# A change to a kernel

A Trainium2 kernel in raw Bass. Each change is traced through the code before it is run; then its result is given, and at the end why.

## The inputs

From the reference program:

~~~python
D_MODEL = 1024
BATCH = 1
SEQ = 2048
DEPTH = 2
A_EXPAND = 2
A_WIDTH = A_EXPAND * D_MODEL
A_GROUPS = 8
A_GROUP_DIM = A_WIDTH // A_GROUPS
CHUNK = 128
HEAD_DIM = 64
Q_HEADS = D_MODEL // HEAD_DIM
KV_HEADS = 2
Q_PER_KV = Q_HEADS // KV_HEADS
WINDOW = 128
ROPE_THETA = 10000.0
EPS = 1e-6
kernel_name = "yoco_gmlp_swa_sink_hybrid"
_drawn_inputs = setup_inputs
def setup_inputs(seed: int = 0) -> dict:
    key = jax.random.key(seed)
    ks = jax.random.split(key, 24)
    na = DEPTH // 2
    nb = DEPTH - na
    D = D_MODEL
    f32 = jnp.float32
    nrm = lambda k, shape, s: jax.random.normal(k, shape, f32) * s
    x = nrm(ks[0], (BATCH, SEQ, D), 1.0)
    c = nrm(ks[1], (BATCH, D), 1.0)
    positions = jnp.broadcast_to(jnp.arange(SEQ, dtype=jnp.int32)[None, :], (BATCH, SEQ))
    return {
        "x": x,
        "c": c,
        "positions": positions,
        "a_norm": 1.0 + nrm(ks[2], (na, D), 0.02),
        "a_ada_w": nrm(ks[3], (na, D, 3 * D), 0.5 * D ** -0.5),
        "a_ada_b": nrm(ks[4], (na, 3 * D), 0.01),
        "a_w_in": nrm(ks[5], (na, D, 3 * A_WIDTH), D ** -0.5),
        "a_ln_g": 1.0 + nrm(ks[6], (na, A_WIDTH), 0.02),
        "a_ln_b": nrm(ks[7], (na, A_WIDTH), 0.02),
        "a_w_s": nrm(ks[8], (na, A_GROUPS, CHUNK, CHUNK), CHUNK ** -0.5),
        "a_b_s": 1.0 + nrm(ks[9], (na, A_GROUPS, CHUNK), 0.02),
        "a_w_out": nrm(ks[10], (na, A_WIDTH, D), A_WIDTH ** -0.5),
        "kv_norm": 1.0 + nrm(ks[11], (D,), 0.02),
        "w_kv": nrm(ks[12], (D, 2 * KV_HEADS * HEAD_DIM), D ** -0.5),
        "b_norm": 1.0 + nrm(ks[13], (nb, D), 0.02),
        "b_ada_w": nrm(ks[14], (nb, D, 3 * D), 0.5 * D ** -0.5),
        "b_ada_b": nrm(ks[15], (nb, 3 * D), 0.01),
        "b_w_in": nrm(ks[16], (nb, D, 2 * Q_HEADS * HEAD_DIM), D ** -0.5),
        "b_sinks": nrm(ks[17], (nb, Q_HEADS), 0.5),
        "b_w_out": nrm(ks[18], (nb, Q_HEADS * HEAD_DIM, D), (Q_HEADS * HEAD_DIM) ** -0.5),
        "final_norm": 1.0 + nrm(ks[19], (D,), 0.02),
    }
def setup_inputs(seed=0):
    import zlib
    import numpy as np
    out = dict(_drawn_inputs(seed))
    spreads = {}
    factors = {'a_norm': 8.0,
     'a_ada_b': 8.0,
     'a_ln_g': 25.585,
     'a_ln_b': 24.779,
     'a_b_s': 8.0,
     'kv_norm': 25.763,
     'b_norm': 25.378,
     'b_ada_b': 8.0,
     'b_sinks': 64.0,
     'final_norm': 7.924}
    for name, (base, spread) in spreads.items():
        noise = np.random.default_rng([zlib.crc32(name.encode()), seed]).standard_normal(out[name].shape)
        drawn = base * np.exp(spread * noise) if base else spread * noise
        out[name] = __import__('jax').numpy.asarray(drawn.astype(out[name].dtype))
    for name, factor in factors.items():
        out[name] = (out[name] * factor).astype(out[name].dtype)
    return out
~~~

## The kernel

This version passes the check below. Parts that the changes do not touch are left out, as marked.

~~~python
import concourse.bass as bass
from concourse import mybir
from contextlib import ExitStack
F32 = mybir.dt.float32
F32R = mybir.dt.float32r
I32 = mybir.dt.int32
U32 = mybir.dt.uint32
ALU = mybir.AluOpType
ACT = mybir.ActivationFunctionType
AXIS_X = mybir.AxisListType.X
P = 128
D = 1024
SEQ = 2048
WIDTH = 2 * D
KT = D // P
T = 512
NG = SEQ // T
NC = T // P
GROUPS = 8
GD = WIDTH // GROUPS
FT = WIDTH // P
HEAD = 64
HEADS = D // HEAD
KVH = 2
# ... lines 25 to 33 left out
PI_BELOW = 3.1415925
UNITS = 44
PIECES = 8 * UNITS
U_V, U_UZ, U_AO, U_Q, U_Z, U_BO = 0, 8, 24, 32, 36, 40
STEPS = 16
# ... lines 39 to 51 stand in the diff
    return kv, block, 4 * (2 * kv + st % 2)
def yoco_kernel(nc, x, c, positions, a_norm, a_ada_w, a_ada_b, a_w_in, a_ln_g, a_ln_b, a_w_s, a_b_s,
                a_w_out, kv_norm, w_kv, b_norm, b_ada_w, b_ada_b, b_w_in, b_sinks, b_w_out,
                final_norm, out):
    ctx = ExitStack()
    with ctx:
        base = (nc.sbuf_base + 63) // 64 * 64
        ctx.enter_context(nc.sbuf_tensor("arena", [P, (nc.sbuf_bytes_remaining - 256) // 4], F32))
        limit = nc.sbuf_top
        here = [base]
        K = 1024
# ... lines 63 to 66 left out
        def place(name, at, shape, dt):
            return nc.alloc_sbuf_tensor_at(name, [P] + shape, dt, offset=at)
        raw_at, whi_at, late_at = region(16 * K), region(16 * K), region(16 * K)
        h0_at, r1_at, r2_at, vy_at, x1_at = (region(16 * K), region(32 * K), region(32 * K),
# ... lines 71 to 90 left out
        cc = place("cc", gt + 14 * K, [2, P], F32)
        wsg = place("wsg", gt + 15 * K, [P], F32)
        adw = place("adw", r2_at, [4, D], F32)
        acc = place("acc", late_at, [D], F32)
        tabi = place("tabi", r2_at, [NG, T], I32)
        tabo = place("tabo", late_at, [2, 2, T], F32)
        tab = place("tab", late_at + 8 * K, [3, T], F32)
        vy = place("vy", vy_at, [GROUPS * 2 * T], F32)
        rows = place("rows", vy_at, [P], F32)
        wsn = place("wsn", vy_at + 4 * K, [GROUPS, P], F32)
        xt = place("xt", vy_at, [KT, T], F32)
        ob = place("ob", vy_at, [KT, T], F32)
        fn = place("fn", late_at, [D], F32)
        bt = place("bt", late_at + 4 * K, [2, 512], F32)
        hfx = place("hfx", late_at + 8 * K, [2, T], F32)
        junk = place("junk", late_at + 12 * K, [D], F32)
        xn = place("xn", vyh_at, [2, D], F32)
        xs = place("xs", r1_at, [NC, D], F32)
        cs = place("cs", vyh_at, [2, T], F32)
# ... lines 110 to 113 left out
        x1 = place("x1", x1_at, [NC, D], F32)
        ks = place("ks", region(10 * K), [KVH, 2, 5 * P], F32R)
        vst = place("vst", region(5 * K), [5, KVH, P], F32R)
        dst = place("dst", region(4 * K), [NC, KVH, P], F32R)
        vf = place("vf", region(2560), [5, P], F32)
        wst = place("wst", region(4 * K), [GROUPS, P], F32)
        rs = place("rs", region(4 * K), [GROUPS * P], F32)
        bsh = place("bsh", region(4 * K), [GROUPS * P], F32)
        gate_a = place("gate_a", region(4 * K), [D], F32)
        gate_b = place("gate_b", region(4 * K), [D], F32)
        ident = place("ident", region(512), [P], F32)
        ot_at = region(1024)
        ot = place("ot", ot_at, [2, P], F32)
        ones = place("ones", ot_at, [P], F32)
# ... lines 128 to 131 left out
        vec = place("vec", region(ROWS * 4), [ROWS], F32)
# ... lines 133 to 138 left out
        sinks, nsinks = small("sinks", HEADS), small("nsinks", HEADS)
        sc = small("sc", KT)
        sct = small("sct", KT)
        ga, sa, gb, sb_ = small("ga", KT), small("sa", KT), small("gb", KT), small("sb", KT)
# ... lines 143 to 157 left out
        ps = ctx.enter_context(nc.psum_tensor("ps", [P, 4096], F32))
        def bank(b, n=512, at=0):
            return ps[:, 512 * b + at:512 * b + at + n]
        tables = nc.dram_tensor("rope_tables", [NG, P, 2, T], F32).ap()
        per = {}
        def sem(name, per_group=0):
            s = ctx.enter_context(nc.semaphore(name))
            per[name] = per_group
            return s
        def at(name, i, k):
            return per[name] * i + k
# ... lines 169 to 175 stand in the diff
        piece_done, kv_full = sem("piece_done", PIECES), sem("kv_full", 4)
        pe_pro, ada_mm = sem("pe_pro"), sem("ada_mm")
        xt_full = sem("xt_full", 8)
# ... lines 179 to 183 left out
        act_pro = sem("act_pro")
        x_sq, h_hi = sem("x_sq", 1), sem("h_hi", 8)
        v_gelu, u_gelu, z_tanh, y_hi = sem("v_gelu", 16), sem("u_gelu", 16), sem("z_tanh", 16), sem("y_hi", 16)
# ... lines 187 to 196 left out
        pool_pro, pool_mask = sem("pool_pro"), sem("pool_mask")
        x_rstd, v_rstd, x1_rstd, x2_rstd = sem("x_rstd", 1), sem("v_rstd", 1), sem("x1_rstd", 4), sem("x2_rstd", 4)
        p_norm, pt_masked = sem("p_norm", 16), sem("pt_masked", 16)
        dve_pro, ada_used = sem("dve_pro"), sem("ada_used")
# ... lines 201 to 212 left out
        tab_ready, sign_done, ga_done, rs_done = (sem("tab_ready"), sem("sign_done"), sem("ga_done"),
                                                  sem("rs_done"))
# ... lines 215 to 219 left out
        def repeat(eng, n, first, body):
            if first:
                body(0, True)
                with eng.Fori(1, n) as j:
                    body(j, False)
            else:
                with eng.Fori(0, n) as j:
                    body(j, False)
        def pieces(i, unit, k):
# ... lines 229 to 234 stand in the diff
        def _(sp):
            wa = a_w_in[0].rearrange("(k p) n -> p k n", p=P)
            wo = a_w_out[0].rearrange("(k p) n -> p k n", p=P)
# ... lines 238 to 240 left out
            def unit(i, half, p, srcs, dsts=None, after_last=False):
                for hh in range(2):
                    if not (isinstance(i, int) and isinstance(half, int) and i == 0 and half == 0):
                        if after_last:
                            done = 2 + 2 * max(LAST.index((p, cnk)) for cnk in range(NC))
                            sp.wait_ge(piece_done, pieces(i, U_AO + 6, done))
                        else:
                            sp.wait_ge(piece_done, pieces(i, 2 * half + p - 2, 4 + 4 * hh if p == 0 else 8))
                    there = raw[p][:, 2 * hh:2 * hh + 2]
                    for src, dst in zip(srcs(2 * hh), dsts(there) if dsts else (there,)):
                        sp.dma_start(dst, src).then_inc(raw_in[2 * p + hh], 16)
# ... lines 252 to 270 stand in the diff
                    for ku in range(2):
                        if isinstance(j, int) and j == 0:
                            continue
                        unit(i, U_V // 2 + j, ku,
                             lambda kt: [wa[:, 4 * ku + kt:4 * ku + kt + 2, bass.ds(WIDTH + 512 * j, 512)]])
                if first:
                    for j in range(4):
                        v_slab(j)
                        ada_piece(2 + j)
                else:
                    with sp.Fori(1, 4) as j:
                        v_slab(j)
                if first:
                    sp.wait_ge(ada_used, 6 * KT)
                    sp.dma_start(tabi[:], positions.rearrange("o (n t) -> o n t", n=NG).broadcast_to([P, NG, T])) \
                        .then_inc(pos_in, 16)
                if not first:
                    sp.wait_ge(y_out, at("y_out", i, 0))
                sp.dma_start(x1[:], x[0, bass.ds(T * i, T), :].rearrange("(c p) d -> p c d", p=P)) \
                    .then_inc(x1_in, 16)
                with sp.Fori(0, GROUPS) as g:
                    for ku in range(2):
                        unit(i, U_UZ // 2 + g, ku,
                             lambda kt: [wa[:, 4 * ku + kt:4 * ku + kt + 2, bass.ds(part + GD * g, GD)]
                                         for part in (0, 2 * WIDTH)],
                             lambda there: (there[:, :, 0:GD], there[:, :, GD:2 * GD]))
                def a_out_units(k):
                    for n in range(2):
                        unit(i, U_AO // 2 + k, n,
                             lambda kt: [wo[:, bass.ds(4 * k + kt, 2), 512 * n:512 * n + 512]])
                a_out_units(0)
                sp.wait_ge(piece_done, pieces(i, U_UZ + 15, 8))
                sp.dma_start(kv_raw[:], wkv).then_inc(kv_in, 16)
                with sp.Fori(1, 4) as k:
                    a_out_units(k)
                def b_units(s, after_last):
                    for ku in range(2):
                        unit(i, U_Q // 2 + s, ku,
                             lambda kt: [wb[:, 4 * ku + kt:4 * ku + kt + 2, bass.ds(512 * s, 512)]], after_last=after_last)
                b_units(0, True)
                sp.wait_ge(t1_full, at("t1_full", i, 8))
                if first:
                    for k in range(2):
                        sp.wait_ge(tab_out[k], 16 * NG // 2)
                sp.dma_start(cs[:], tables[bass.ds(i, 1)].rearrange("o p a t -> (o p) a t")).then_inc(cs_in, 16)
                with sp.Fori(1, 4) as s:
                    b_units(s, False)
                for k in range(2):
# ... lines 319 to 321 left out
                    if k == 0:
# ... lines 323 to 329 left out
                        if not first:
                            sp.wait_ge(final, at("final", i, 0))
# ... lines 332 to 343 left out
            sp.wait_ge(y_out, 64 * NG)
        @block.gpsimd
        def _(pool):
# ... lines 347 to 354 left out
            for q in range(4):
                rows32 = slice(32 * q, 32 * q + 32)
                pool.drain()
                g.memset(sign[rows32], -1.0 if q % 2 == 0 else 1.0)
# ... lines 359 to 367 stand in the diff
            g.affine_select(out=keep[:], in_=keep[:], compare_op=ALU.is_ge, fill=0.0, base=0,
                            pattern=[[1, P]], channel_multiplier=-1)
            g.affine_select(out=prev[:], in_=prev[:], compare_op=ALU.is_gt, fill=0.0, base=0,
                            pattern=[[1, P]], channel_multiplier=-1)
            g.affine_select(out=bias0[:], in_=bias0[:], compare_op=ALU.is_ge, fill=BIG, base=0,
                            pattern=[[-1, P]], channel_multiplier=1)
# ... lines 374 to 382 stand in the diff
                    pool.wait_ge(w_hi, at("w_hi", i, 2 * (2 * half + p) + hh + 1))
                    g.tensor_tensor(wlo[p][:, rows_], raw[p][:, rows_], whi[p][:, rows_].bitcast(F32),
                                    ALU.subtract).then_inc(w_lo, 1)
            def rstd(dst, src, tmp, signal):
                pool.nop(nofuse=True)
                g.tensor_scalar(tmp, src, 1.0 / D, EPS, ALU.mult, ALU.add)
                pool.drain()
                g.tensor_tensor(dst, tmp, mhalf[:, 0:tmp.shape[1]], ALU.pow).then_inc(signal, 1)
# ... lines 391 to 399 stand in the diff
                    lo(i, j, 0)
                    lo(i, j, 1)
                pool.wait_ge(v_mean, at("v_mean", i, 1))
                pool.nop(nofuse=True)
                g.tensor_scalar(v_tmp[:], mv[:, :, 1], 1.0, EPS, ALU.mult, ALU.add)
# ... lines 405 to 424 left out
                for st in range(STEPS + 2):
                    if st >= 2:
# ... lines 427 to 430 left out
                        g.tensor_tensor(pt[:, k % 2, 2:4].rearrange("p a (h q) -> p (a h) q", h=4),
                                        pt[:, k % 2, 0:2].bitcast(F32).rearrange("p a (h q) -> p (a h) q", h=4),
                                        keep[:, None, :].broadcast_to([P, 8, P]), ALU.mult).then_inc(pt_masked, 1)
# ... lines 434 to 456 left out
                    rstd(r2[:, cnk:cnk + 1], ssq2[:, cnk:cnk + 1], r2t[:, cnk:cnk + 1], x2_rstd)
            groups(pool, group)
# ... lines 459 to 478 stand in the diff
                    arrived = raw_in[2 * p + hh]
                    act.wait_ge(arrived, at(arrived_name(p, hh), i, 16 * (half + 1 + extra)))
# ... lines 481 to 485 left out
            def x_squares(n):
                for cnk in range(NC):
                    act.drain()
                    if cnk == 0:
                        act.wait_ge(x_in, at("x_in", n, 16))
                    last = squares(xs, ssq, cnk)
                last.then_inc(x_sq, 1)
            def h_round(n):
                for kt in range(KT):
                    act.wait_ge(xt_full, at("xt_full", n, kt + 1))
                    if kt >= 2:
                        act.wait_ge(h_lo, at("h_lo", n, kt - 1))
                    for dst_ in (hfx[:, kt % 2, :], h_tile(kt, 0)):
# ... lines 499 to 509 stand in the diff
                if n >= 2:
                    act.wait_ge(roped, at("roped", i, n - 1))
                for q in range(4):
                    o = 32 * (q ^ 1)
                    last = s.activation(zb[32 * q:32 * q + 32, 2 * (n % 2), :], ps[o:o + 32, 512 * b:512 * b + 512],
                                        ACT.Copy)
                last.then_inc(swapped, 1)
# ... lines 517 to 525 left out
            def z_act(i, n):
# ... lines 527 to 531 left out
                s.activation(zb[:, n % 4, :], bank(n % 4), ACT.Tanh, scale=0.5).then_inc(zb_tanh, 1)
# ... lines 533 to 536 left out
            def group(i):
                first = isinstance(i, int)
                def v_slab(j, extra=0):
                    hi(i, j + 1, 0, extra=extra)
                    for cnk in range(NC):
                        act.wait_ge(piece_done, pieces(i, U_V + 2 * j + 1, 2 * cnk + 2))
                        dst = vy[:, bass.ds(2048 * j, 2048)].rearrange("p (g c n) -> p g c n", g=2, c=NC)
                        s.activation(dst[:, :, cnk, :], bank(4 + cnk).rearrange("p (g n) -> p g n", g=2),
                                     ACT.Gelu_apprx_tanh).then_inc(v_gelu, 1)
                    hi(i, j + 1, 1, extra=extra)
                if first:
                    for j in range(4):
                        v_slab(j, 1 if j == 3 else 0)
                else:
                    with act.Fori(0, 3) as j:
                        v_slab(j)
                    v_slab(3, 1)
                def uz_slab(g, peeled, units=True):
                    if units:
# ... lines 556 to 558 left out
                    for ft in range(2):
                        act.wait_ge(piece_done, pieces(i, U_UZ + 2 * g + 1, 2 * ft + 2))
                        s.activation(gu[:, ft, :], bank(ft), ACT.Gelu_apprx_tanh).then_inc(u_gelu, 1)
                    for ft in range(2):
                        act.wait_ge(piece_done, pieces(i, U_UZ + 2 * g + 1, 2 * ft + 6))
                        s.activation(wz[:, ft, :], bank(2 + ft), ACT.Tanh, scale=0.5).then_inc(z_tanh, 1)
# ... lines 565 to 604 left out
                def x1_squares(cnk):
                    act.drain()
                    act.wait_ge(x1_ready, at("x1_ready", i, cnk + 1))
                    squares(x1, ssq1, cnk).then_inc(x1_sq, 1)
# ... lines 609 to 617 left out
                def copy_kv(cnk):
                    act.wait_ge(kv_full, at("kv_full", i, cnk + 1))
                    s.activation(kf[:, cnk, :], bank(cnk, P), ACT.Copy)
                    s.activation(vf[:, cnk + 1, :], bank(cnk, P, P), ACT.Copy).then_inc(kv_copied, 1)
# ... lines 622 to 646 left out
                s.activation(ks[64:P, 1, 0, P:5 * P], zb[64:P, 1, :], ACT.Copy).then_inc(k_hi, 1)
# ... lines 648 to 715 left out
                for cnk in range(NC):
                    act.drain()
                    act.wait_ge(x2_ready, at("x2_ready", i, cnk + 1))
                    squares(x1, ssq2, cnk).then_inc(x2_sq, 1)
                for cnk in range(NC):
                    act.wait_ge(final, at("final", i, cnk + 1))
                    act.dma_start(out[0, bass.ds(T * i + P * cnk, P), :], x1[:, cnk, :]).then_inc(y_out, 16)
            groups(act, group)
        @block.vector
        def _(dve):
# ... lines 726 to 728 left out
            dve.wait_ge(pe_pro, 1)
            v.tensor_copy(vec[:], bank(0, ROWS)).then_inc(dve_pro, 1)
# ... lines 731 to 733 left out
            dve.wait_ge(act_pro, 1)
# ... lines 735 to 737 left out
            def ada_sum(piece):
                for kt in range(KT):
                    n = KT * piece + kt
                    dve.drain()
                    dve.wait_ge(ada_in[n % 4], 16 * (n // 4 + 1))
                    if kt == 0:
                        if piece >= 1:
                            dve.wait_ge(ada_mm, piece)
                        v.tensor_scalar(acc[:], adw[:, n % 4, :], sc[:, 0:1], None, ALU.mult) \
                            .then_inc(ada_used, 1)
                    else:
                        v.scalar_tensor_tensor(acc[:], adw[:, n % 4, :], sc[:, kt:kt + 1], acc[:],
                                               ALU.mult, ALU.add).then_inc(ada_used, 1)
            def ada_columns(b, col, row_bias, row_norm, g_dst, s_dst):
                v.tensor_tensor(s_dst, bank(b, KT, col), cols(row_bias, KT), ALU.add)
                v.tensor_tensor(g_dst, bank(b, KT, col + KT), cols(row_bias + KT, KT), ALU.add)
                dve.drain()
                v.scalar_tensor_tensor(g_dst, g_dst, 1.0, cols(row_norm, KT), ALU.add, ALU.mult)
                dve.drain()
            def x_scale(n):
                dve.wait_ge(x_rstd, at("x_rstd", n, 1))
                for cnk in range(NC):
                    last = v.tensor_scalar(xs[:, cnk, :], xs[:, cnk, :], x_rs[:, cnk:cnk + 1], None, ALU.mult)
                last.then_inc(x_norm, 1)
            def h_stage(n, kts=range(KT)):
                for kt in kts:
                    dve.wait_ge(h_hi, at("h_hi", n, kt + 1))
                    v.tensor_tensor(h_tile(kt, 1), hfx[:, kt % 2, :], h_tile(kt, 0).bitcast(F32), ALU.subtract) \
                        .then_inc(h_lo, 1)
            ada_sum(0)
            x_scale(0)
            ada_sum(1)
            dve.wait_ge(ada_mm, 2)
# ... lines 771 to 784 stand in the diff
                v.tensor_scalar(tab[:, 0, :], tabi[:, j, :], freq[:], None, ALU.mult)
                if j >= 2:
                    dve.wait_ge(tab_out[j % 2], 16)
                    dve.nop(nofuse=True)
                for m, turn in ((0, 0.25), (1, 0.0)):
# ... lines 790 to 804 left out
                    last = v.tensor_scalar(tabo[:, j % 2, m, :], tab[:, 2, :], -PI_BELOW, None, ALU.max)
                last.then_inc(tab_ready, 1)
# ... lines 807 to 811 left out
            def rope(i, n, b):
# ... lines 813 to 815 left out
                v.tensor_tensor(whole, bank(b), cs[:, 0, :], ALU.mult).then_inc(rope_read, 1)
                v.tensor_tensor(other, other, cs[:, 1, :], ALU.mult)
                dve.drain()
                v.tensor_tensor(whole, whole, other, ALU.add).then_inc(roped, 1)
# ... lines 820 to 829 left out
            def z_gate(i, n):
                dve.wait_ge(zb_tanh, at("zb_tanh", i, n + 1))
                v.scalar_tensor_tensor(zb[:, n % 4, :], zb[:, n % 4, :], 1.0, bank(n % 4),
                                       ALU.add, ALU.mult).then_inc(zb_used, 1)
# ... lines 834 to 841 left out
            def group(i):
                first = isinstance(i, int)
                def v_stats(j):
                    for cnk in range(NC):
                        dve.wait_ge(v_gelu, at("v_gelu", i, 4 * j + cnk + 1))
# ... lines 847 to 861 stand in the diff
                    dve.wait_ge(piece_done, pieces(i, 0, 0))
                    dve.nop(nofuse=True)
                dve.drain()
                for cnk in range(NC):
                    last = v.bn_aggr(mv[:, cnk, :], stats[:, cnk].rearrange("p j s -> p (j s)"))
                last.then_inc(v_mean, 1)
# ... lines 868 to 871 left out
                def uz_group(g, peeled):
# ... lines 873 to 879 left out
                    for cnk in range(NC):
                        last = v.tensor_scalar(vs[:, cnk, :], vy[:, bass.ds(1024 * g + GD * cnk, GD)],
                                               v_rs[:, cnk:cnk + 1], v_nm[:, cnk:cnk + 1], ALU.mult, ALU.add)
                    last.then_inc(vs_ready, 1)
# ... lines 884 to 890 left out
                    for ft in range(2):
                        dve.wait_ge(mix_full, at("mix_full", i, 2 * g + ft + 1))
                        v.scalar_tensor_tensor(gu[:, ft, :].rearrange("p (c t) -> p c t", c=NC),
# ... lines 894 to 896 left out
                                               ALU.mult, ALU.add).then_inc(mix_used, 1)
                    dve.drain()
                    v.tensor_tensor(vy[:, bass.ds(1024 * g, 1024)].rearrange("p (f t) -> p f t", f=2),
                                    wz[:], gu[:], ALU.mult).then_inc(y_done, 1)
# ... lines 901 to 923 left out
                def residual(n, cnk, ready, gate, tmp, done, signal):
# ... lines 925 to 930 left out
                    ins = v.tensor_tensor(x1[:, cnk, 512 * n:512 * n + 512], x1[:, cnk, 512 * n:512 * n + 512],
                                          tmp, ALU.add)
                    if signal is not None:
# ... lines 934 to 940 stand in the diff
                v.tensor_copy(vst[:, 0], vst[:, 4].bitcast(F32))
                v.tensor_copy(vf[:, 0, :], vf[:, 4, :]).then_inc(shifted, 1)
                def complete(k):
                    n, cnk = LAST[k]
                    residual(n, cnk, pieces(i, U_AO + 6, 2 * k + 2), gate_a, bt[:, k % 2, :], None,
# ... lines 946 to 975 left out
                def hb_whole(kt):
                    dve.drain()
                    v.tensor_scalar(zb[:, kt % 2, :], xt[:, kt, :], gb[:, kt:kt + 1], sb_[:, kt:kt + 1],
                                    ALU.mult, ALU.add).then_inc(hb_f, 1)
# ... lines 980 to 1001 left out
                v.tensor_tensor(df[:], vf[:, 1:5, :], vf[:, 0:4, :], ALU.subtract).then_inc(d_f, 1)
# ... lines 1003 to 1011 left out
                for st in range(STEPS + 3):
# ... lines 1013 to 1042 left out
                    if st >= 3:
# ... lines 1044 to 1048 left out
                        v.tensor_tensor(ob[64:P, f0:f0 + 2, P * blk:P * blk + P], high[:, :, 1, :], ot[64:P],
                                        ALU.add).then_inc(o_done, 1)
# ... lines 1051 to 1064 left out
                if first:
                    x_scale(1)
                else:
                    with dve.If(i < NG - 1):
                        x_scale(i + 1)
# ... lines 1070 to 1081 stand in the diff
                    v.scalar_tensor_tensor(x1[:, cnk, :], x1[:, cnk, :], r2[:, cnk:cnk + 1], fn[:],
                                           ALU.mult, ALU.mult).then_inc(final, 1)
            groups(dve, group)
        @block.tensor
        def _(pe):
            t_ = nc.tensor
            def split3(dst, stat, mov, start, stop):
                t_.matmul(dst, stat[0], mov[0], start=start, stop=False)
# ... lines 1090 to 1096 stand in the diff
                for m in range(KT):
# ... lines 1098 to 1107 stand in the diff
                for kt in kts:
                    if kt >= 4:
                        pe.wait_ge(h_hi, at("h_hi", n, kt - 3))
                    for cnk in range(NC):
                        last = t_.transpose(bank(kt % 4, P, P * cnk), xs[:, cnk, P * kt:P * kt + P], ident[:])
                    last.then_inc(xt_full, 1)
            ada_columns(0, 7, P)
# ... lines 1115 to 1131 stand in the diff
                first = isinstance(i, int)
                def half_pieces(unit, piece, before=None, parity=None, ks=range(8)):
                    for k in ks:
# ... lines 1135 to 1139 left out
                        for m in range(2):
                            last = piece(j, 2 * hh + m)
                        last.then_inc(piece_done, 1)
                def v_slab(j):
                    for ku in range(2):
                        pe.wait_ge(h_lo, at("h_lo", i, 4 * ku + 4))
                        def bank_read(cnk):
                            if ku > 0:
                                return
                            if not (isinstance(j, int) and j == 0):
                                pe.wait_ge(v_gelu, at("v_gelu", i, 4 * j + cnk - 3))
                            elif not first:
                                pe.wait_ge(bo_read, at("bo_read", i, cnk - 3))
                        def piece(cnk, k):
                            kt = 4 * ku + k
                            tok = slice(P * cnk, P * cnk + P)
                            return split3(bank(4 + cnk), (h_tile(kt, 0)[:, tok], h_tile(kt, 1)[:, tok]),
                                          (whi[ku][:, k, :], wlo[ku][:, k, :]), kt == 0, kt == KT - 1)
# ... lines 1158 to 1171 stand in the diff
                        v_slab(j)
                pe.wait_ge(v_gelu, at("v_gelu", i, 16))
                pe.nop(nofuse=True)
                def feature_piece(ku, act_of, banks=0):
                    def piece(j, k):
# ... lines 1177 to 1184 left out
                def uz_slab(g, peeled):
# ... lines 1186 to 1195 left out
                    for ft in range(2):
                        if not peeled:
                            pe.wait_ge(mix_used, at("mix_used", i, 2 * g - 1 + ft))
                        for cnk in range(NC):
                            last = t_.matmul(bank(4 + ft, P, P * cnk), vs[:, cnk, P * ft:P * ft + P], wsg[:],
                                             start=True, stop=True)
                        last.then_inc(mix_full, 1)
# ... lines 1203 to 1205 left out
                def y_piece(ku, n):
                    def piece(cnk, k):
# ... lines 1208 to 1220 left out
                def a_out_end(k_):
                    n, cnk = LAST[k_]
                    for k in range(4):
                        if cnk == 0 and k % 2 == 0:
                            weights(i, U_AO + 6 + n, k // 2)
                        last = y_piece(3, n)(cnk, k)
                        if k % 2 == 1:
                            last.then_inc(piece_done, 1)
                def x1_transposes(cnk):
                    pe.wait_ge(x1_norm, at("x1_norm", i, cnk + 1))
                    for hh in range(2):
                        for k in range(4):
                            last = t_.transpose(bank(4 * hh + cnk, P, P * k),
                                                xn[:, cnk % 2, 512 * hh + P * k:512 * hh + P * k + P], ident[:])
                        last.then_inc(t1_full, 1)
                def kv_chunk(cnk):
# ... lines 1237 to 1240 left out
                    for kt in range(KT):
                        last = split3(bank(cnk, 256), (kvn[:, cnk, kt, 0, :], kvn[:, cnk, kt, 1, :]),
                                      (kv_hi[:, kt, :], kv_lo[:, kt, :]), kt == 0, kt == KT - 1)
                    last.then_inc(kv_full, 1)
# ... lines 1245 to 1264 left out
                for cnk in range(NC):
                    last = k_transpose(cnk)
                last.then_inc(kt_full, 1)
# ... lines 1268 to 1270 left out
                def filler(f):
                    unit = U_Q + 2 + f // 8
                    ku = unit % 2
                    def bank_read(j):
                        if unit == 34:
                            q_read(j)
                        elif unit == 36:
                            q_read(4 + j)
                        elif unit == 38:
                            pe.wait_ge(zb_used, at("zb_used", i, 1 + j))
                    half_pieces(unit, feature_piece(ku, hb_of), bank_read, ku, (f % 8,))
                def logits(st):
# ... lines 1283 to 1288 left out
                    for h in range(4):
# ... lines 1290 to 1292 left out
                        last = t_.matmul(dst_, q, ks[:, kv, 1, P * blk:P * blk + 2 * P], start=False, stop=True)
                    last.then_inc(s_full, 1)
                def p_transposes(k):
# ... lines 1296 to 1298 left out
                    for h in range(4):
                        last = t_.transpose(bank(6, P, P * h), pp[:, k % 2, h, :], ident[:])
                    last.then_inc(pt_full, 1)
                def values(k):
# ... lines 1303 to 1308 left out
                    p4 = pt[:, k % 2]
                    t_.matmul(bank(7), vst[:, blk, kv, :], p4[:, 0, :], start=True, stop=False)
# ... lines 1311 to 1318 stand in the diff
                        values(st - 3)
                    filler(f + 1)
                    if st >= 1:
                        p_transposes(st - 1)
                    for k in range(2, FILLERS[st]):
                        filler(f + k)
                def b_out(k, n, ks_):
# ... lines 1326 to 1334 left out
                    def piece(cnk, kk):
# ... lines 1336 to 1386 left out
~~~

## The check

Each version is built for the chip and then run in the instruction-level simulator with its race detector on. The run must end, and the outputs must be finite and agree with the reference within bounds. A version can fail by a data race, a semaphore race, a deadlock, NaN or inf, wrong values, a read of memory that it has not written, or a refusal by the build. The simulator fills memory that was never written with NaN and refuses most reads of bytes that still belong to an earlier tile.

## Change 1, to the kernel above

~~~diff
--- before.py
+++ after.py
@@ -39,13 +39,14 @@
 ROW_C, ROW_AN, ROW_KVN, ROW_BN, ROW_LNG, ROW_LNB, ROW_AB, ROW_BB = 0, 8, 16, 24, 32, 48, 64, 80
 ROWS = 96
 SMALL = 1536
-HALF_AT_STEP = {3: [(36, 0)], 4: [(36, 1)], 5: [(37, 0)], 6: [(37, 1)], 7: [(38, 0)], 8: [(38, 1)], 10: [(39, 0)],
-                11: [(39, 1)], 12: [(40, 0)], 14: [(40, 1)], 16: [(41, 0)], 17: [(41, 1), (42, 0), (42, 1)]}
-Q_AT_STEP = {3: (("in", 4),), 4: (("in", 5), ("out", 4), ("in", 6)), 5: (("out", 5), ("in", 7)),
-             6: (("out", 6), ("out", 7))}
+HALF_AT_STEP = {2: [(36, 0)], 3: [(36, 1)], 5: [(37, 0)], 6: [(37, 1)], 7: [(38, 0)], 8: [(38, 1)], 11: [(39, 0)],
+                12: [(39, 1)], 13: [(40, 0)], 14: [(40, 1)], 16: [(41, 0)], 17: [(41, 1), (42, 0), (42, 1)]}
+Q_AT_STEP = {2: (("in", 4),), 3: (("in", 5), ("out", 4), ("in", 6)), 4: (("out", 5), ("in", 7)),
+             5: (("out", 6), ("out", 7))}
 Z_AT_STEP = {8: (0,), 9: (1, 2), 10: (3,), 13: (4,), 14: (5,), 15: (6, 7)}
 OZ_AT_STEP = {11: (0,), 12: (1, 2), 13: (3,)}
-FILLERS = [5] + [3] * 13 + [2] * 2
+AHEAD = 2
+FILLERS = [5, 3, 3, 3, 2, 2, 2] + [3] * 8 + [2]
 LAST = [(0, 0), (0, 1), (0, 2), (1, 0), (1, 1), (0, 3), (1, 2), (1, 3)]
 def step_of(st):
     kv, block = st // 8, (st % 8) // 2
@@ -169,7 +170,7 @@
         raw_in = [sem(f"raw_in{q}", 16 * (UNITS // 2 + GROUPS)) for q in range(4)]
         kv_in = sem("kv_in", 16)
         x_in, x1_in, fn_in, cs_in = (sem("x_in", 16), sem("x1_in", 16), sem("fn_in", 16), sem("cs_in", 16))
-        rows_in, ws_in, bs_in, bc_in = sem("rows_in"), sem("ws_in"), sem("bs_in"), sem("bc_in")
+        rows_in, ws_in, bs_in, bc_in = [sem(f"rows_in{k}") for k in range(2)], sem("ws_in"), sem("bs_in"), sem("bc_in")
         ada_in = [sem(f"ada_in{r}") for r in range(4)]
         pos_in, tab_out = sem("pos_in"), [sem(f"tab_out{k}") for k in range(2)]
         y_out = sem("y_out", 64)
@@ -229,6 +230,14 @@
             return PIECES * i + 8 * unit + k
         def in_halves(unit, k):
             return (k % 4, k // 4) if unit % 2 == 0 else (k // 2, k % 2)
+        ROW_SOURCES = ((ROW_C, c), (ROW_AN, a_norm), (ROW_AB, a_ada_b[:, 0:2 * D]), (ROW_LNG, a_ln_g),
+                       (ROW_LNB, a_ln_b), (ROW_BN, b_norm), (ROW_BB, b_ada_b[:, 0:2 * D]),
+                       (ROW_KVN, kv_norm.rearrange("(o n) -> o n", o=1)))
+        def load_rows(eng, sources, arrived):
+            for at_row, src in sources:
+                n = src.shape[1] // P
+                eng.dma_start(rows[at_row:at_row + n, :], src.rearrange("o (r q) -> (o r) q", q=P)) \
+                    .then_inc(arrived, 16)
         def h_tile(kt, hl):
             return h_low[:, kt, hl, :] if kt < 4 else h_high[:, kt - 4, hl, :]
         @block.sync
@@ -252,19 +261,23 @@
             def load_x(n):
                 rows_ = x[0, bass.ds(T * n, T), :].rearrange("(c p) d -> p c d", p=P)
                 sp.dma_start(xs[:], rows_).then_inc(x_in, 16)
-            def ada_piece(piece):
+            def ada_piece(piece, kts=range(KT)):
                 w = (a_ada_w if piece < 3 else b_ada_w)[0]
-                for kt in range(KT):
+                for kt in kts:
                     n = KT * piece + kt
                     if n >= 4:
                         sp.wait_ge(ada_used, n - 3)
                     sp.dma_start(adw[:, n % 4, :], w[P * kt:P * kt + P, D * (piece % 3):D * (piece % 3) + D]) \
                         .then_inc(ada_in[n % 4], 16)
+            load_rows(sp, ROW_SOURCES[:4], rows_in[0])
+            ada_piece(0, range(4))
             load_x(0)
+            ada_piece(0, range(4, KT))
+            ada_piece(1, range(2))
             unit(0, 0, 0, lambda kt: [wa[:, kt:kt + 2, WIDTH:WIDTH + 512]])
+            ada_piece(1, range(2, 5))
             unit(0, 0, 1, lambda kt: [wa[:, 4 + kt:6 + kt, WIDTH:WIDTH + 512]])
-            ada_piece(0)
-            ada_piece(1)
+            ada_piece(1, range(5, KT))
             def group(i):
                 first = isinstance(i, int)
                 def v_slab(j):
@@ -359,9 +372,6 @@
                 pool.drain()
                 g.iota(fexp[rows32], [[0, 1]], base=0, channel_multiplier=1, allow_small_or_imprecise_dtypes=True)
             pool.drain()
-            g.memset(ks[:].bitcast(F32), 0.0)
-            g.memset(vst[:].bitcast(F32), 0.0)
-            g.memset(vf[:], 0.0)
             pool.drain()
             g.affine_select(out=ident[:], in_=ident[:], compare_op=ALU.not_equal, fill=1.0, base=0,
                             pattern=[[-1, P]], channel_multiplier=1)
@@ -374,9 +384,9 @@
             g.tensor_scalar(fexp[:], fexp[:], -1.0 / 32, 0.0, ALU.mult, ALU.add)
             pool.drain()
             g.tensor_tensor(freq[:], fbase[:], fexp[:], ALU.pow).then_inc(pool_pro, 1)
-            pool.wait_ge(ws_in, 16)
-            g.affine_select(out=wsn[:], in_=wsn[:], compare_op=ALU.is_ge, fill=0.0, base=0,
-                            pattern=[[0, GROUPS], [-1, P]], channel_multiplier=1).then_inc(pool_mask, 1)
+            g.memset(ks[:].bitcast(F32), 0.0)
+            g.memset(vst[:].bitcast(F32), 0.0)
+            g.memset(vf[:], 0.0)
             def lo(i, half, p, halves=(0, 1)):
                 for hh in halves:
                     rows_ = slice(2 * hh, 2 * hh + 2)
@@ -391,9 +401,13 @@
             def x_stage(n):
                 pool.wait_ge(x_sq, at("x_sq", n, 1))
                 rstd(x_rs[:], ssq[:], x_tmp[:], x_rstd)
+            x_stage(0)
             lo(0, 0, 0)
             lo(0, 0, 1)
-            x_stage(0)
+            pool.drain()
+            pool.wait_ge(ws_in, 16)
+            g.affine_select(out=wsn[:], in_=wsn[:], compare_op=ALU.is_ge, fill=0.0, base=0,
+                            pattern=[[0, GROUPS], [-1, P]], channel_multiplier=1).then_inc(pool_mask, 1)
             def group(i):
                 first = isinstance(i, int)
                 with pool.Fori(1, 5) as j:
@@ -459,20 +473,9 @@
         @block.scalar
         def _(act):
             s = nc.scalar
-            n_rows = 0
-            for at_row, src in ((ROW_C, c), (ROW_AN, a_norm), (ROW_KVN, kv_norm.rearrange("(o n) -> o n", o=1)),
-                                (ROW_BN, b_norm), (ROW_LNG, a_ln_g), (ROW_LNB, a_ln_b),
-                                (ROW_AB, a_ada_b[:, 0:2 * D]), (ROW_BB, b_ada_b[:, 0:2 * D])):
-                n = src.shape[1] // P
-                act.dma_start(rows[at_row:at_row + n, :], src.rearrange("o (r q) -> (o r) q", q=P)) \
-                    .then_inc(rows_in, 16)
-                n_rows += 1
-            act.dma_start(wsn[:], a_w_s.rearrange("o g t s -> t (o g) s")).then_inc(ws_in, 16)
-            act.dma_start(bsh[:], a_b_s.rearrange("o g t -> o (g t)").broadcast_to([P, GROUPS * P])) \
-                .then_inc(bs_in, 16)
-            act.dma_start(gate_a[:], a_ada_b[:, 2 * D:3 * D].broadcast_to([P, D])).then_inc(bc_in, 16)
-            act.dma_start(gate_b[:], b_ada_b[:, 2 * D:3 * D].broadcast_to([P, D])).then_inc(bc_in, 16)
-            act.dma_start(sinks[:], b_sinks.broadcast_to([P, HEADS])).then_inc(bc_in, 16)
+            load_rows(act, ROW_SOURCES[4:], rows_in[1])
+            act.wait_ge(dve_pro, 1)
+            s.activation(sct[:], vec[:, ROW_C:ROW_C + KT], ACT.Tanh, scale=0.5).then_inc(act_pro, 1)
             def hi(i, half, p, extra=0, halves=(0, 1)):
                 for hh in halves:
                     rows_ = slice(2 * hh, 2 * hh + 2)
@@ -499,11 +502,15 @@
                         last = s.activation(dst_, bank(kt % 4), ACT.Identity, bias=sa[:, kt:kt + 1],
                                             scale=ga[:, kt:kt + 1])
                     last.then_inc(h_hi, 1)
+            x_squares(0)
             hi(0, 0, 0)
             hi(0, 0, 1)
-            act.wait_ge(dve_pro, 1)
-            s.activation(sct[:], vec[:, ROW_C:ROW_C + KT], ACT.Tanh, scale=0.5).then_inc(act_pro, 1)
-            x_squares(0)
+            act.dma_start(wsn[:], a_w_s.rearrange("o g t s -> t (o g) s")).then_inc(ws_in, 16)
+            act.dma_start(bsh[:], a_b_s.rearrange("o g t -> o (g t)").broadcast_to([P, GROUPS * P])) \
+                .then_inc(bs_in, 16)
+            act.dma_start(gate_a[:], a_ada_b[:, 2 * D:3 * D].broadcast_to([P, D])).then_inc(bc_in, 16)
+            act.dma_start(gate_b[:], b_ada_b[:, 2 * D:3 * D].broadcast_to([P, D])).then_inc(bc_in, 16)
+            act.dma_start(sinks[:], b_sinks.broadcast_to([P, HEADS])).then_inc(bc_in, 16)
             act.wait_ge(ga_done, 1)
             h_round(0)
             def swap_halves(i, n, b):
@@ -771,14 +778,6 @@
             ada_columns(7, P, ROW_AB, ROW_AN, ga[:], sa[:])
             v.tensor_copy(lngh[:, 0:1], lngh[:, 0:1]).then_inc(ga_done, 1)
             h_stage(0)
-            dve.wait_ge(pe_pro, 2)
-            v.tensor_copy(wst[:].rearrange("p g t -> p (g t)"), ps[:, 512:1536]).then_inc(dve_pro, 1)
-            dve.wait_ge(pe_pro, 3)
-            v.tensor_copy(rs[:], ps[:, 512:1536]).then_inc(rs_done, 1)
-            dve.wait_ge(bs_in, 16)
-            v.tensor_scalar(bsh[:], bsh[:], 0.5, None, ALU.mult)
-            dve.wait_ge(bc_in, 48)
-            v.tensor_scalar(nsinks[:], sinks[:], -1.0, None, ALU.mult)
             def table(j):
                 dve.drain()
                 dve.wait_ge(pos_in, 16)
@@ -847,15 +846,27 @@
                         src = vy[:, bass.ds(2048 * j, 2048)].rearrange("p (g c n) -> p g c n", g=2, c=NC)
                         v.bn_stats(stats[:, cnk, bass.ds(j, 1), :].rearrange("p o s -> p (o s)"), src[:, :, cnk, :])
                 if first:
-                    for j in range(4):
-                        ada_sum(2 + j)
-                        if j == 1:
-                            v.tensor_tensor(gate_a[:], gate_a[:], ps[:, 0:1024], ALU.add).then_inc(dve_pro, 1)
-                        v_stats(j)
-                    dve.wait_ge(ada_mm, 5)
-                    ada_columns(2, 0, ROW_BB, ROW_BN, gb[:], sb_[:])
+                    dve.wait_ge(bc_in, 48)
+                    v.tensor_scalar(nsinks[:], sinks[:], -1.0, None, ALU.mult)
+                    dve.wait_ge(bs_in, 16)
+                    v.tensor_scalar(bsh[:], bsh[:], 0.5, None, ALU.mult)
+                    ada_sum(2)
+                    v_stats(0)
+                    dve.wait_ge(pe_pro, 2)
+                    v.tensor_copy(wst[:].rearrange("p g t -> p (g t)"), ps[:, 1024:2048]).then_inc(dve_pro, 1)
+                    dve.wait_ge(ada_mm, 3)
+                    v.tensor_tensor(gate_a[:], gate_a[:], ps[:, 0:1024], ALU.add).then_inc(dve_pro, 1)
+                    ada_sum(3)
+                    v_stats(1)
+                    dve.wait_ge(pe_pro, 3)
+                    v.tensor_copy(rs[:], ps[:, 1024:2048]).then_inc(rs_done, 1)
+                    ada_sum(4)
+                    v_stats(2)
+                    ada_sum(5)
+                    v_stats(3)
+                    ada_columns(0, 0, ROW_BB, ROW_BN, gb[:], sb_[:])
                     dve.wait_ge(ada_mm, 6)
-                    v.tensor_tensor(gate_b[:], gate_b[:], ps[:, 0:1024], ALU.add).then_inc(dve_pro, 1)
+                    v.tensor_tensor(gate_b[:], gate_b[:], ps[:, 1024:2048], ALU.add).then_inc(dve_pro, 1)
                 else:
                     with dve.Fori(0, 4) as j:
                         v_stats(j)
@@ -934,7 +945,7 @@
                         ins.then_inc(signal, 1)
                 dve.wait_ge(x1_in, at("x1_in", i, 16))
                 if first:
-                    dve.wait_ge(pool_pro, 1)
+                    dve.wait_ge(pool_mask, 1)
                     for k in range(2):
                         dve.wait_ge(tab_out[k], 16 * NG // 2)
                 v.tensor_copy(ks[:, :, :, 0:P], ks[:, :, :, 4 * P:5 * P].bitcast(F32))
@@ -1070,12 +1081,17 @@
                 for cnk in range(NC):
                     gather(0, cnk)
                 if first:
-                    h_stage(1)
+                    h_stage(1, range(4))
                 else:
                     with dve.If(i < NG - 1):
-                        h_stage(i + 1)
+                        h_stage(i + 1, range(4))
                 for cnk in range(NC):
                     gather(1, cnk)
+                if first:
+                    h_stage(1, range(4, 8))
+                else:
+                    with dve.If(i < NG - 1):
+                        h_stage(i + 1, range(4, 8))
                 dve.wait_ge(fn_in, at("fn_in", i, 16))
                 for cnk in range(NC):
                     dve.wait_ge(x2_rstd, at("x2_rstd", i, cnk + 1))
@@ -1090,7 +1106,8 @@
                 t_.matmul(dst, stat[0], mov[1], start=False, stop=False)
                 return t_.matmul(dst, stat[1], mov[0], start=False, stop=stop)
             pe.wait_ge(pool_pro, 1)
-            pe.wait_ge(rows_in, 16 * 8)
+            for k in range(2):
+                pe.wait_ge(rows_in[k], 16 * 4)
             t_.transpose(bank(0, ROWS), rows[0:ROWS, :], ident[0:ROWS, 0:ROWS]).then_inc(pe_pro, 1)
             def ada_columns(piece, b, col):
                 pe.wait_ge(ada_used, KT * (piece + 1))
@@ -1098,10 +1115,10 @@
                     last = t_.matmul(bank(b, 1, col + m), acc[:, P * m:P * m + P], ones[:, 0:1],
                                      start=True, stop=True)
                 last.then_inc(ada_mm, 1)
-            def ada_rows(piece):
+            def ada_rows(piece, b):
                 pe.wait_ge(ada_used, KT * (piece + 1))
                 for n in range(2):
-                    last = t_.matmul(bank(n), ones[:], acc[:, 512 * n:512 * n + 512], start=True, stop=True)
+                    last = t_.matmul(bank(b + n), ones[:], acc[:, 512 * n:512 * n + 512], start=True, stop=True)
                 last.then_inc(ada_mm, 1)
             def x_transposes(n, kts):
                 pe.wait_ge(x_norm, at("x_norm", n, 1))
@@ -1115,17 +1132,18 @@
             x_transposes(0, range(4))
             ada_columns(1, 7, P + KT)
             x_transposes(0, range(4, 8))
-            pe.wait_ge(h_hi, 8)
-            pe.wait_ge(pool_mask, 1)
-            for g in range(GROUPS):
-                last = t_.transpose(ps[:, 512 + P * g:512 + P * g + P], wsn[:, g, :], ident[:])
-            last.then_inc(pe_pro, 1)
-            pe.wait_ge(dve_pro, 2)
-            for n in range(2):
-                last = t_.matmul(bank(1 + n), ones[:], wst[:, 4 * n:4 * n + 4, :].rearrange("p g t -> p (g t)"),
-                                 start=True, stop=True)
-            last.then_inc(pe_pro, 1)
-            pe.wait_ge(rs_done, 1)
+            def spatial_transposes():
+                pe.wait_ge(pool_mask, 1)
+                pe.wait_ge(h_hi, 8)
+                for g in range(GROUPS):
+                    last = t_.transpose(ps[:, 1024 + P * g:1024 + P * g + P], wsn[:, g, :], ident[:])
+                last.then_inc(pe_pro, 1)
+            def spatial_row_sums():
+                pe.wait_ge(dve_pro, 2)
+                for n in range(2):
+                    last = t_.matmul(bank(2 + n), ones[:], wst[:, 4 * n:4 * n + 4, :].rearrange("p g t -> p (g t)"),
+                                     start=True, stop=True)
+                last.then_inc(pe_pro, 1)
             def weights(i, unit, hh):
                 pe.wait_ge(w_lo, at("w_lo", i, 2 * unit + hh + 1))
             def group(i):
@@ -1158,14 +1176,17 @@
                         half_pieces(U_V + 2 * j + ku, piece, bank_read, ku)
                 v_slab(0)
                 if first:
-                    ada_rows(2)
-                    for j in range(1, 4):
-                        v_slab(j)
-                        if j < 3:
-                            ada_columns(2 + j, 2, KT * (j - 1))
-                        else:
-                            pe.wait_ge(dve_pro, 3)
-                            ada_rows(5)
+                    spatial_transposes()
+                    ada_rows(2, 0)
+                    v_slab(1)
+                    spatial_row_sums()
+                    pe.wait_ge(dve_pro, 3)
+                    ada_columns(3, 0, 0)
+                    v_slab(2)
+                    ada_columns(4, 0, KT)
+                    v_slab(3)
+                    pe.wait_ge(rs_done, 1)
+                    ada_rows(5, 2)
                     pe.wait_ge(dve_pro, 4)
                 else:
                     with pe.Fori(1, 4) as j:
@@ -1311,8 +1332,10 @@
                     t_.matmul(bank(7), vst[:, blk, kv, :], p4[:, 1, :], start=False, stop=False)
                     t_.matmul(bank(7), dst[:, blk, kv, :], p4[:, 2, :], start=False, stop=False)
                     t_.matmul(bank(7), dst[:, blk, kv, :], p4[:, 3, :], start=False, stop=True).then_inc(pv_full, 1)
+                for f in range(AHEAD):
+                    filler(f)
                 for st in range(STEPS):
-                    f = sum(FILLERS[:st])
+                    f = AHEAD + sum(FILLERS[:st])
                     logits(st)
                     filler(f)
                     if st >= 3:
~~~

### Trace

1. Hunks in diff order.
 - Step tables: HALF_AT_STEP, Q_AT_STEP and FILLERS are re-timed, and AHEAD = 2 is new.
 - rows_in becomes two semaphores.
 - ROW_SOURCES and load_rows are new; they write rows.
 - SP: four row loads come first, and ada pieces interleave with load_x and units 0 and 1 (adw, ada_in, ada_used).
 - Pool: memsets of ks, vst, vf move after pool_pro; x_stage(0) precedes lo; the wsn mask comes after a drain (pool_mask).
 - Act: four row loads, sct early, x_squares(0) before hi, and the wsn, bsh, gate and sinks loads after hi.
 - DVE: copies to wst and rs, and the bsh and nsinks scaling, move from the prologue into group 0's v phase, at banks 2 and 3.
 - DVE: the shift of ks waits on pool_mask; h_stage(n+1) is split around gather(1, ·).
 - PE: two rows_in waits; ada_rows takes a bank; the spatial transposes and row sums move into group 0, after v_slab(0) and v_slab(1); two fillers run before logits(0).

2. Filler count. The old sum is 5 + 39 + 4 = 48. The new sum is 5 + 9 + 6 + 24 + 2 = 46, plus AHEAD = 48, over 16 entries with none below 2. Units 34 to 39 are covered once each.

3. Do the earlier halves deadlock? Starting fillers per step are st0 2, st1 7, st2 10, st3 13, st4 16, st5 18, st6 20, st7 22, st8 25, st9 28, st10 31, st11 34, st12 37, st13 40, st14 43, st15 46.
 - Unit 36 needs unit 34 finished (f = 7, in st1) and is used at f = 16 (st4); its halves are at steps 2 and 3.
 - Unit 37 needs f = 15 (st3) and is used at f = 24 (st7); steps 5 and 6.
 - Unit 38 needs f = 23 (st7); its second half is at step 8 and its first use is f = 32 (st10).
 - Unit 39 needs f = 31 (st10); steps 11 and 12, first use f = 40 (st13).
 - Unit 40's second half needs f = 39 (st12); step 14.

 Each conversion falls after its release and before its use.

4. Q and Z reads. Q input 4 needs f = 9 (st1) and is at step 2. Input 6 needs f = 13, the first filler of st3, and is at step 3. Z 2 needs f = 29, the second filler of st9, at step 9. The old schedule had the same form: z 7 at step 15 with f = 47, second in st15. For that filler PE needs values(st-3), whose inputs come from earlier steps by the visible offsets (the masks at `if st >= 2`, the outputs at `if st >= 3`). The bodies of logits and values are partly left out; no cycle shows in the printed lines.

5. Rows. SP adds 4 × 16 on rows_in[0] and Act 4 × 16 on rows_in[1]. PE waits `rows_in[k], 16 * 4` on both, the full total of each. The Trainium skill, on the DMA page, says that only the full count means all data has landed; the full total of the four loads meets that.

6. Prologue waits for a cycle. SP's ada_piece(0, 4..7) needs ada_used 1 to 4, from ada_sum(0), which needs sct, which needs the rows. All the rows are issued before any of those waits. The later piece 1 loads need ada_used up to 12, which lies past x_scale(0). That needs Pool's x_stage(0), then Act's x_squares(0), then load_x, which SP issued earlier. Act and Pool do these before hi and lo, so nothing loops back.

7. PSUM of the moved work.
 - The transposes write `ps[:, 1024 + P * g ...]`, banks 2 and 3, after h_hi 8.
 - DVE copies them to wst and raises dve_pro to 2; PE's row sums wait for that.
 - rs_done guards ada_rows(5, 2).
 - gate_a's sum reads banks 0 and 1 and raises dve_pro to 3, which ada_columns(3, 0, 0) awaits.
 - DVE's ada_columns(0, 0, ...) follows ada_sum(5), whose first kt waits ada_mm 5, so both column sets are present.
 - v_slab uses banks 4 to 7.

 The banks close.

8. SBUF of the moved work. What else lives where wsn lives during v_slab(0)? The placements are `vy = place("vy", vy_at, [GROUPS * 2 * T], F32)`, 8192 words or 32 KiB from vy_at, and `wsn = place("wsn", vy_at + 4 * K, [GROUPS, P], F32)`, bytes 4096 to 8191 of the same region. Neither line is in the diff.

9. Who writes vy, and when? Act's v_slab(0) does `act.wait_ge(piece_done, pieces(i, U_V + 2 * j + 1, 2 * cnk + 2))` and then writes `dst[:, :, cnk, :]` of `vy[:, bass.ds(2048 * j, 2048)]`. With j = 0 the view (g c n) covers words 1024g + 256·cnk to +255. For cnk 0, g = 1 that is bytes 4096 to 5119, wsn rows g = 0 and 1. For cnk 3 it is bytes 7168 to 8191, wsn rows 6 and 7. All of wsn is overwritten by the four gelus of slab 0.

10. Who reads wsn, and when? In the old code PE read it before group 0, so every piece_done followed the transposes in PE program order. Now PE runs `v_slab(0)` and then `spatial_transposes()`, which reads `wsn[:, g, :]`. Unit 1 is odd, so in_halves gives (k//2, k%2), and cnk 0 completes at piece 2 of 8. Act may therefore write bytes 4096 to 5119 while PE is still on cnk 1 to 3, and the transposes come later still.

11. Does anything else hold the gelu back? Before it, Act does only `hi(i, j + 1, 0, ...)`, which waits on raw_in; that load waits on unit 0's piece_done. Neither waits on pe_pro 2 or dve_pro 2. PE's waits in spatial_transposes, pool_mask 1 and h_hi 8, concern earlier events, not the gelu. The first wait of v_slab(1) on v_gelu comes after the transposes in PE order. So the Act write and the PE read of the same SBUF bytes have no edge between them. The overview page of the Trainium skill says the engines run in parallel and are ordered only through semaphores.

12. A second pair in the same bytes: Pool's affine_select reads and writes wsn after ws_in. Act's gelu does not wait on pool_mask. Pool later does lo for unit 2, but the gelu of slab 0 needs only units 0 and 1, whose w_lo increments come before the mask in Pool's program. So the mask is also unordered against the gelu. Act issues the wsn load ahead of its gelu with no wait on ws_in of its own.

13. Remaining places. ks, vst and vf are zeroed before the drain and the mask, and DVE waits `pool_mask, 1` before shifting. The h_stage split keeps kt 0 to 7 in order; the gather bodies are left out. acc is re-used only behind ada_mm through ada_sum's kt = 0 wait. These raise nothing.

14. Weighing. The overlap of wsn with vy's first slab is present on every schedule: the accesses share bytes and lack an edge, whatever the timing. If the run went on, the likely order (gelu first) would also give wrong spatial weights, but the race detector should meet the unordered accesses first. The forecast is a data race in SBUF between Act's slab 0 gelu and the mask and transposes of wsn.

Verdict before the run: it fails with a data race (chance of passing: 3 in 100).

### Result

The version failed with a data race.

~~~text
RaceCondition: Single-core race (core 0)
WRITE(vy_77) without proper synchronization with prior op WRITE(wsn_79) which is Pool instruction #36, but this WRITE is only synchronized with Pool instructions through #35.
Prior Instruction I-915 :  PL TensorScalarAffineSelect wait:S[ws_in]>=16 out=[dt.float32@wsn_79_set:[[1024, 128], [1, 1024]]] in=[R[Pool_zero], dt.float32@wsn_79_set:[[1024, 128], [1, 1024]]] base=0 pattern=[[0, 8], [-1, 128]] channel_multiplier=1 compare_op=AluOpType.is_ge fill_value=nan  update:S[pool_mask]++1
Current Instruction I-1673 : ACT Activation wait:S[piece_done]>=10 out=[dt.float32@vy_77_set:[[8192, 128], [1024, 2], [1, 256]]] in=[dt.float32@ps_set+2048:[[4096, 128], [1, 512]], 0, 1, 0] func=ActivationFunctionType.Gelu_apprx_tanh  update:S[v_gelu]++1
~~~

## Trying a fix

Step 12 found this pair: Pool's mask I-915 (#36, wsn_79) against Act's slab 0 gelu I-1673 (vy_77, `piece_done` >= 10), synchronized only through #35. Moving wsn 4 KiB up, into slab 1's bytes, orders mask and transposes before that slab's `piece_done`, keeping the new schedule.

~~~diff
--- before.py
+++ after.py
@@ -99,5 +99,5 @@
         vy = place("vy", vy_at, [GROUPS * 2 * T], F32)
         rows = place("rows", vy_at, [P], F32)
-        wsn = place("wsn", vy_at + 4 * K, [GROUPS, P], F32)
+        wsn = place("wsn", vy_at + 8 * K, [GROUPS, P], F32)
         xt = place("xt", vy_at, [KT, T], F32)
         ob = place("ob", vy_at, [KT, T], F32)
~~~

Slab 0 writes bytes 0 to 8191 of vy; wsn then takes 8192 to 12287, first overwritten by slab 1, whose gelu waits for `piece_done` 26. PE reaches that count after `pool_mask` and the transposes, and the mask follows `ws_in`, so load, mask and reads are all ordered. No space is added. The risk is a left-out tile at that offset, or a later fault in the re-timed fillers or the split `h_stage`, which the stopped run never reached. Chance of passing: 80 in 100.

The patched version passed the check.

The run confirms that with `wsn` in slab 1's bytes its load, mask and reads raise no race, and that the check finds no later fault behind the first; the forecast's worry about left-out tiles at that offset did not come true. The patched version was not run on a chip. The patch cures the fault: it adds no wait and gives up nothing of the change.

## Why change 1 failed

The deciding rule is on the overview page of the Trainium skill: engines are ordered only through semaphores.

In the passing kernel PE waited for `pool_mask` and read `wsn` before group 0, so every `piece_done` of group 0 carried that order to Act.

A chip could be harmed (not run): PE still has six pieces of unit 1 left, before it reads `wsn`, when `piece_done` lets the gelu start. If the wait of `hi` for unit 2's load has passed early enough, PE would transpose gelu output.

The trace in hindsight. The forecast before the run was right. Steps 8 to 12 decided it, and these points hold: the byte overlap, the gelu's wait, the mask after both `lo` calls. The message names the mask's write from step 12, not the PE read of steps 10 and 11; that read belongs to the same fault, and in the patched version it is ordered before the first write of `vy` to those bytes. Step 11's "does only" leaned on the left-out end of `hi`; the message settles for the mask that no edge was hidden there. Step 4 leaned on left-out parts of `logits` and `values`, step 13 on the `gather` bodies. The failing run stopped before those; the patched version keeps the new schedule and passes. Wrong spatial weights were not run.

To carry over. When work moves past the first use of a region that shares bytes with its operand, compare the byte ranges and check that each load, mask and read of the operand is ordered before the new tenant's first write to those bytes.
